# Transformer block with two self-attentions, memory cross-attention and a gated feed-forward

A Trainium2 kernel in Tile, and a series of changes to it. Each change is traced through the code, then its result is given.

The kernel normalises `x`, runs two kinds of self-attention, a gated merge, cross-attention to `mem` and a gated feed-forward with a final norm. Each fp32 operand of a matrix product is split into a high and a low F32R part, and in `prod` TensorE forms three products per pair of operands in PSUM. `feed` interleaves queued `Job` generators with the attention units; the last of them, `last_job`, add `wco` products to the four `xs` tiles and store these in `x_d`. `FeedForward` computes both of its matrix products with the seven block products of `ORDER`: `make` prepares weights `AHEAD` items early, `mm` accumulates, `after` evacuates, and `down` repeats the scheme for the second matrix. Tile generates all semaphores, and the `bufs` of each tag ("wsp", "xs", "xn", "raw", "t1", "t2" and the PSUM tags) bound how many tiles are live at once.

## The inputs

The reference program's inputs, by name, type and shape:

~~~text
x: float32 [1, 1024, 1024]
mem: float32 [1, 256, 1024]
norm_mix_g: float32 [1, 1024]
w_in: float32 [1, 1024, 5120]
lam_q1: float32 [1, 64]
lam_k1: float32 [1, 64]
lam_q2: float32 [1, 64]
lam_k2: float32 [1, 64]
subln_g: float32 [1, 128]
rel_bias: float32 [1, 8, 513]
w_up_a: float32 [1, 512, 1024]
w_up_b: float32 [1, 512, 1024]
w_out: float32 [1, 1024, 1024]
norm_cross_g: float32 [1, 1024]
norm_mem_g: float32 [1, 1024]
w_cq: float32 [1, 1024, 1024]
w_ckv: float32 [1, 1024, 2048]
w_co: float32 [1, 1024, 1024]
norm_ffn_g: float32 [1, 1024]
w_gate_up: float32 [1, 1024, 5632]
w_down: float32 [1, 2816, 1024]
norm_final_g: float32 [1024]
~~~

## The kernel

This version passes the check below. Parts that the changes do not touch are left out, as marked.

~~~python
from contextlib import ExitStack
import numpy as np
import concourse.bass as bass
import concourse.tile as tile
from concourse import mybir
from concourse.masks import make_identity
F32 = mybir.dt.float32
F32R = mybir.dt.float32r
BF16 = mybir.dt.bfloat16
AF = mybir.ActivationFunctionType
ALU = mybir.AluOpType
AX = mybir.AxisListType
P = 128
S = 1024
D = 1024
NT = S // P
KT = D // P
HALF = 512
NMEM = 256
DFF = 2816
FT = DFF // P
EPS = 1e-6
NEG = -1e30
LAM_INIT = 0.2
AHEAD = 4
LAG = 1
F0, FA, FB, W0, W1 = 3, 5.5, 3.8, 0.3, 1.2
BW = (0.5, 0.9, 1.3, 1.3)
def build(tc, x, mem, wqk, wv, wg, wup, wout, wcq, wck, wcv, wco, wgu, wdn,
# ... lines 30 to 33 left out
    cst = ctx.enter_context(tc.tile_pool(name="cst", bufs=1))
    sm = ctx.enter_context(tc.tile_pool(name="sm", bufs=4))
    wp = ctx.enter_context(tc.tile_pool(name="wp", bufs=2))
    t1p = ctx.enter_context(tc.tile_pool(name="t1", bufs=8))
    psctx = ExitStack()
    psum = psctx.enter_context(tc.tile_pool(name="ps", bufs=1, space=bass.MemoryType.PSUM))
    dram = ctx.enter_context(tc.tile_pool(name="dr", bufs=1, space=bass.MemoryType.DRAM))
    ident = cst.tile([P, P], F32, name="ident")
    make_identity(nc, ident)
    mhalf = cst.tile([P, 1], F32, name="mhalf")
    pool.memset(mhalf, -0.5)
    def acc_tile():
        return psum.tile([P, HALF], F32, name="acc", tag="acc", bufs=2)
    def big_tile():
        return psum.tile([P, 2, HALF], F32, name="s", tag="s", bufs=2)
    def tr_tile():
        return psum.tile([P, HALF], F32, name="tr", tag="tr", bufs=1)
    def av_tile():
        return psum.tile([P, HALF], F32, name="av", tag="av", bufs=1)
    def t1_tile(shape):
        return t1p.tile(shape, F32R, name="t1", tag="t1")
    def split(hi, lo, src, hi_eng, lo_eng):
        if hi_eng is act:
            act.copy(out=hi, in_=src)
        elif hi_eng is dve:
            dve.tensor_copy(out=hi, in_=src)
        else:
            pool.tensor_scalar(out=hi, in0=src, scalar1=1.0, scalar2=0.0, op0=ALU.mult, op1=ALU.add)
        lo_eng.tensor_tensor(out=lo, in0=src, in1=hi.bitcast(F32), op=ALU.subtract)
    def unit(src, hi_eng=act):
        raw = wp.tile([P, D], F32, name="raw", tag="raw", bufs=2)
        sp.dma_start(out=raw, in_=src)
        w = wp.tile([P, 2, D], F32R, name="wsp", tag="wsp", bufs=3)
        split(w[:, 0], w[:, 1], raw, hi_eng, dve)
        return w
    def prod(acc, terms):
        n = len(terms)
        for i, (lh, ll, rh, rl) in enumerate(terms):
            pe.matmul(acc, lh, rh, start=(i == 0), stop=False)
            pe.matmul(acc, ll, rh, start=False, stop=False)
            pe.matmul(acc, lh, rl, start=False, stop=(i == n - 1))
    def rstd_of(ss, n):
        ms = sm.tile([P, 1], F32, name="ms")
        pool.tensor_scalar(out=ms, in0=ss, scalar1=1.0 / n, scalar2=EPS, op0=ALU.mult, op1=ALU.add)
        r = sm.tile([P, 1], F32, name="rstd")
        pool.tensor_tensor(out=r, in0=ms, in1=mhalf, op=ALU.pow)
        return r
    def rms(xt, gbc, dst):
        ss = sm.tile([P, 1], F32, name="ss")
        act.activation(dst, xt, AF.Square, accum_out=ss)
        r = rstd_of(ss, D)
        dve.scalar_tensor_tensor(out=dst, in0=xt, scalar=r, in1=gbc, op0=ALU.mult, op1=ALU.mult)
    def norm_T(xt, gbc, xn, dst_of):
        rms(xt, gbc, xn)
        to_T(xn, dst_of)
# ... lines 89 to 97 left out
    class HT:
        def __init__(self, mk):
            self.t = {(g, h, s): mk([P, 4, HALF]) for h in range(2) for g in range(2) for s in range(2)}
        def dst(self, tt):
            h, o = divmod(tt, 4)
            return lambda g: tuple(self.t[g, h, s][:, :, o * P:(o + 1) * P] for s in range(2))
        def mov(self, k, h):
            return [self.t[k // 4, h, s][:, k % 4, :] for s in range(2)]
        def sta(self, k, tt):
            h, o = divmod(tt, 4)
            return [self.t[k // 4, h, s][:, k % 4, o * P:(o + 1) * P] for s in range(2)]
    def proj_T(acc, w, src, h):
        prod(acc, [(w[:, 0, k * P:(k + 1) * P], w[:, 1, k * P:(k + 1) * P], *src.mov(k, h)) for k in range(KT)])
    ya_d = [dram.tile([P, S], F32, name=f"ya{i}") for i in range(4)]
    yb_d = [dram.tile([P, S], F32, name=f"yb{i}") for i in range(4)]
    sg_d = [dram.tile([P, S], F32, name=f"sg{i}") for i in range(16)]
    x_d = [dram.tile([P, 2, D], F32, name=f"xd{i}") for i in range(4)]
    class Feed:
        def __init__(self):
            self.q = []
            self.ahead = []
        def add(self, *jobs):
            self.q.extend(jobs)
        def first(self, *jobs):
            i = 1 if self.q and self.q[0].gen is not None else 0
            self.q[i:i] = jobs
# ... lines 124 to 136 left out
        def fill(self, us):
            while us > 0 and self.q:
                us -= self.step()
        def need(self, *jobs):
            for j in jobs:
                while not j.done:
                    self.step()
        def drain(self):
            while self.q:
                self.step()
    class Job:
        def __init__(self, ws, fn):
            self.ws, self.fn, self.gen, self.done = ws, fn, None, False
        def load(self):
            self.ws.load()
        def run(self):
            return self.fn(self.ws.t)
    class Units:
        def __init__(self, *srcs, hi_eng=act):
            self.srcs, self.t, self.hi_eng = srcs, None, hi_eng
        def load(self):
            if self.t is None:
                self.t = [unit(s, self.hi_eng) for s in self.srcs]
    def prod_steps(acc, terms, us):
        n = len(terms)
        for i, (lh, ll, rh, rl) in enumerate(terms):
            pe.matmul(acc, lh, rh, start=(i == 0), stop=False)
            pe.matmul(acc, ll, rh, start=False, stop=False)
            pe.matmul(acc, lh, rl, start=False, stop=(i == n - 1))
            yield us
    def projT_steps(acc, w, src, h):
        return prod_steps(acc, [(w[:, 0, k * P:(k + 1) * P], w[:, 1, k * P:(k + 1) * P], *src.mov(k, h)) for k in range(KT)], 0.65)
    feed = Feed()
    stage = []
    hT = HT(t1_tile)
    with tc.tile_pool(name="at", bufs=1, reuse_waits="tile") as at:
        stage[:] = [lambda: at.tile([P, HALF], F32, name="gst", tag="gst", bufs=2)]
        def v_jobs(g, nh, dv):
            ws = Units(wv[2 * g], wv[2 * g + 1], hi_eng=pool if g == 0 else act)
            vt = []
            def run(tt):
                def go(w):
                    if tt % 2 == 0:
                        vt.append(at.tile([P, 2, HALF], F32R, name="v", tag="v", bufs=4))
                    acc = acc_tile()
                    terms = [(*hT.sta(k, tt), w[k // 4][:, 0, (k % 4) * 256:(k % 4 + 1) * 256],
                              w[k // 4][:, 1, (k % 4) * 256:(k % 4 + 1) * 256]) for k in range(KT)]
                    yield from prod_steps(acc[:, :256], terms, 0.33)
                    dst = vt[tt // 2][:, tt % 2].rearrange("p (h s d) -> p s h d", s=2, d=dv)
                    split(dst[:, 0], dst[:, 1], acc[:, :256].rearrange("p (h d) -> p h d", d=dv), act, dve)
                return go
            return [Job(ws, run(tt)) for tt in range(NT)], lambda kt: vt[kt // 2][:, kt % 2]
        def gate_job(i, h, ws):
            def go(w):
                acc = acc_tile()
                yield from projT_steps(acc, w[0], hT, h)
                st = stage[0]()
                act.copy(out=st, in_=acc)
                sp.dma_start(out=sg_d[i][:, h * HALF:(h + 1) * HALF], in_=st)
            return Job(ws, go)
        class QK:
            def __init__(self, iq, ik, is_a):
                self.k = None
                self.q = {}
                uk, uq = Units(wqk[ik]), Units(wqk[iq])
                self.jobs = [Job(u, self.go(wh, h, is_a)) for h in range(2) for wh, u in (("k", uk), ("q", uq))]
            def go(self, which, h, is_a):
                def run(w):
                    acc = acc_tile()
                    yield from projT_steps(acc, w[0], hT, h)
                    hs = slice(h * HALF, (h + 1) * HALF)
                    if which == "k":
                        if self.k is None:
                            self.k = at.tile([P, 2, S], F32R, name="kst", tag="kst", bufs=2)
                        m = self.k[:, :, hs]
                    else:
                        qt = self.q[h] = at.tile([P, 4, HALF], F32R, name="qst", tag="qst", bufs=3)
                        m = qt[:, 0:2]
                    sc = 0.125 if which == "q" else 1.0
                    f = at.tile([P, HALF], F32, name="rf", tag="rf", bufs=2)
                    if is_a:
                        z = at.tile([P, HALF], F32, name="r1", tag="r1", bufs=2)
                        act.activation(z, acc, AF.Copy, scale=sc)
                        for b in range(4):
                            src, dst = b * 32, (b ^ 1) * 32
                            sp.dma_start(out=f[dst:dst + 32], in_=z[src:src + 32])
                        pool.tensor_tensor(out=z, in0=z, in1=cs[:, 0, hs], op=ALU.mult)
                        dve.tensor_tensor(out=f, in0=f, in1=cs[:, 1, hs], op=ALU.mult)
                        dve.tensor_tensor(out=f, in0=f, in1=z, op=ALU.add)
                    else:
                        act.activation(f, acc, AF.Copy, scale=sc)
                    act.copy(out=m[0:64, 0], in_=f[0:64])
                    act.copy(out=m[64:128, 1], in_=f[64:128])
                    pool.tensor_tensor(out=m[64:128, 0], in0=f[0:64], in1=m[0:64, 0].bitcast(F32), op=ALU.subtract)
                    dve.tensor_tensor(out=m[0:64, 1], in0=f[64:128], in1=m[64:128, 1].bitcast(F32), op=ALU.subtract)
                    if which == "q":
                        qf = qt.bitcast(F32)
                        sp.dma_start(out=qf[0:64, 2:4], in_=qf[64:128, 0:2])
                        sp.dma_start(out=qf[64:128, 2:4], in_=qf[0:64, 0:2])
# ... lines 236 to 246 left out
        class UnitA:
            def __init__(self, h, b, qk, v, vj):
                self.h, self.b, self.qk, self.v = h, b, qk, v
                self.pre_s = qk.jobs[:2] if b < 4 else qk.jobs
                self.pre_t = vj[:b + 1]
                self.weight = W0 + W1 * (b + 1) / 8
            def s(self):
                b = self.b
                nk = P * (b + 1)
                p = self.p = at.tile([P, 2, S], F32, name="pp", tag="pa", bufs=2)
                nmx = sm.tile([P, 2], F32, name="nmx")
                sums = sm.tile([P, 2], F32, name="sums")
# ... lines 259 to 265 left out
                rs = self.rs = sm.tile([P, 2], F32, name="rs")
                dve.reciprocal(rs, sums)
                coef = sm.tile([P, 1], F32, name="coef")
                dve.scalar_tensor_tensor(out=coef, in0=sums[:, 0:1], scalar=nlam, in1=rs[:, 1:2], op0=ALU.mult, op1=ALU.mult)
                dve.scalar_tensor_tensor(out=p[:, 0, :nk], in0=p[:, 1, :nk], scalar=coef, in1=p[:, 0, :nk], op0=ALU.mult, op1=ALU.add)
            def groups(self):
                return list(range(0, self.b + 1, 4))
            def tr(self, k0):
# ... lines 274 to 278 left out
                pt = self.pt = at.tile([P, 2, HALF], F32R, name="pt", tag="pt", bufs=2)
                split(pt[:, 0, :n * P], pt[:, 1, :n * P], tr[:, :n * P], act, dve)
                return pt
            def avs(self, k0, pt):
# ... lines 283 to 294 left out
                o = self.o = at.tile([P, 2, P], F32, name="o", tag="o", bufs=3)
                act.copy(out=o[:, 0], in_=av[:, P:2 * P])
                dve.tensor_tensor(out=o[:, 1], in0=av[:, 0:P], in1=o[:, 0], op=ALU.add)
                ss = sm.tile([P, 1], F32, name="ssa")
# ... lines 299 to 302 left out
            def end(self):
                if self.b == 0:
                    self.yt[0] = at.tile([P, S], F32, name="yt", tag="yt", bufs=1)
# ... lines 306 to 311 left out
        class UnitB:
            def __init__(self, pair, c, j, qk, v, vj):
                self.pair, self.c, self.j, self.qk, self.v = pair, c, j, qk, v
                self.pre_s = qk.jobs[:2] if j < 2 else qk.jobs
                self.pre_t = vj[:2 * j + 2]
                self.weight = BW[j]
            def s(self):
                c = self.c
                if c == 0 and self.j == 0:
                    bts = self.bt[0] = at.tile([P, 2, 640], F32, name="bt", tag="cs", bufs=1)
# ... lines 322 to 326 left out
                pp = at.tile([P, 2, 640], F32, name="pb", tag="pa", bufs=2)
                for b in (2 * self.j, 2 * self.j + 1):
# ... lines 329 to 335 left out
                    mx = sm.tile([P, 1], F32, name="mx")
                    dve.tensor_tensor(out=pv, in0=sv, in1=bt[:, 640 - nk:].rearrange("p (a b) -> p a b", a=nb), op=ALU.add)
                    dve.tensor_reduce(out=mx, in_=p[:, :nk], axis=AX.X, op=ALU.max, negate=True)
                    sums = sm.tile([P, 1], F32, name="sumb")
                    act.activation(p[:, :nk], p[:, :nk], AF.Exp, bias=mx, accum_out=sums)
                    rs = sm.tile([P, 1], F32, name="rsb")
                    dve.reciprocal(rs, sums)
                    pool.tensor_scalar(out=p[:, :nk], in0=p[:, :nk], scalar1=rs, scalar2=0.0, op0=ALU.mult, op1=ALU.add)
            def groups(self):
                return list(range(self.ps[0][1], 2 * self.j + 2, 2))
            def tr(self, kt):
                j, ps = self.j, self.ps
                tr = tr_tile()
                pt = at.tile([P, 2, HALF], F32R, name="pt", tag="pt", bufs=2)
# ... lines 350 to 360 left out
            def avs(self, kt, pt):
# ... lines 362 to 373 left out
                if c == 0 and j == 0:
                    self.yt[0] = at.tile([P, S], F32, name="yt", tag="yt", bufs=1)
                yt = self.yt[0]
                o = at.tile([P, 256], F32, name="o", tag="o", bufs=3)
                act.copy(out=o[0:64], in_=av[64:128, :256])
                dve.tensor_tensor(out=yt[c * 64:c * 64 + 64, j * 256:(j + 1) * 256], in0=av[0:64, :256], in1=o[0:64], op=ALU.add)
            def end(self):
                if self.c == 1 and self.j == 3:
                    sp.dma_start(out=yb_d[self.pair], in_=self.yt[0])
# ... lines 383 to 400 left out
        gbc = at.tile([P, D], F32, name="gbc", tag="yt", bufs=1)
        for tt in range(NT):
            xt = at.tile([P, 2, D], F32, name="xt", tag=("pa", "qst")[tt % 2], bufs=(2, 3)[tt % 2])
# ... lines 404 to 412 left out
        lv = at.tile([P, 4, 64], F32, name="lv", tag="o", bufs=3)
        sp.dma_start(out=lv.rearrange("p a b -> p (a b)"), in_=lamv.partition_broadcast(P))
        lp = at.tile([P, 2, 64], F32, name="lp", tag="o", bufs=3)
        ls = cst.tile([P, 2], F32, name="ls")
# ... lines 417 to 419 left out
        nlam = cst.tile([P, 1], F32, name="nlam")
        dve.tensor_tensor(out=nlam, in0=ls[:, 1:2], in1=ls[:, 0:1], op=ALU.subtract)
        dve.tensor_scalar(out=nlam, in0=nlam, scalar1=-LAM_INIT, scalar2=None, op0=ALU.add)
        g08 = cst.tile([P, P], F32, name="g08")
        sp.dma_start(out=g08, in_=subln_g.partition_broadcast(P))
        pool.tensor_scalar(out=g08, in0=g08, scalar1=1.0 - LAM_INIT, scalar2=0.0, op0=ALU.mult, op1=ALU.add)
        cs = at.tile([P, 2, S], F32, name="cs", tag="cs", bufs=1)
# ... lines 427 to 434 left out
        def flush():
            nonlocal pend
            if pend:
                un, g, pt = pend
                pend = None
                un.avs(g, pt)
                if g == un.groups()[-1]:
                    ended.append((step, un))
        step = 0
        def ends(age):
            while ended and step - ended[0][0] >= age:
                ended.pop(0)[1].end()
# ... lines 447 to 470 left out
    with tc.tile_pool(name="late", bufs=1, reuse_waits="tile") as lt:
        def t2_tile(shape):
            return lt.tile(shape, F32R, name="t2", tag="t2", bufs=8)
        stage[:] = [lambda: lt.tile([P, HALF], F32, name="gst", tag="xs", bufs=4)]
        def row_tile(name="xn"):
            return lt.tile([P, D], F32, name=name, tag="xn", bufs=3)
        def gain_tile(g):
            t = row_tile("gbc")
            sp.dma_start(out=t, in_=g.partition_broadcast(P))
            return t
# ... lines 481 to 489 left out
        for c in range(8):
            w = unit(wup[c])
            sgt = lt.tile([P, 2, S], F32, name="sgt", tag="xs", bufs=4)
# ... lines 493 to 508 left out
        for i in range(4):
            t = lt.tile([P, 2, D], F32, name="xs", tag="xs", bufs=4)
            sp.dma_start(out=t, in_=x[i * 256:(i + 1) * 256, :].rearrange("(a p) d -> p a d", p=P))
            xs.append(t)
        def xrow(tt):
            return xs[tt // 2][:, tt % 2]
        alt = [lambda: big_tile()[:, 0]]
        cnt = [0]
        def out_acc():
            cnt[0] += 1
            return alt[cnt[0] % len(alt)]()
        def out_steps(sta, ws, n, cc, tt):
            acc = out_acc()
            yield from prod_steps(acc, [(*sta(k, tt), ws[k // 2][:, 0, (k % 2) * HALF:(k % 2 + 1) * HALF],
                                         ws[k // 2][:, 1, (k % 2) * HALF:(k % 2 + 1) * HALF]) for k in range(n)], 0.65)
            xr = xrow(tt)[:, cc * HALF:(cc + 1) * HALF]
            dve.tensor_tensor(out=xr, in0=xr, in1=acc, op=ALU.add)
        def add_out(*a):
            for _ in out_steps(*a):
                pass
        mT, kT, vm = [], [], []
        def mem_norm():
            gm = gain_tile(g_mem)
            mT.extend(t1_tile([P, 8, NMEM]) for _ in range(2))
            for mt in range(2):
                t = row_tile("memt")
                sp.dma_start(out=t, in_=mem[mt * P:(mt + 1) * P, :])
                norm_T(t, gm, row_tile(), lambda g: tuple(mT[s][:, g * 4:(g + 1) * 4, mt * P:(mt + 1) * P] for s in range(2)))
        def ck_job(c):
            def go(w):
                w = w[0]
                if c == 0:
                    kT.extend(t1_tile([P, 8, NMEM]) for _ in range(2))
                acc = acc_tile()
                yield from prod_steps(acc[:, :NMEM], [(w[:, 0, k * P:(k + 1) * P], w[:, 1, k * P:(k + 1) * P], mT[0][:, k], mT[1][:, k])
                                                      for k in range(KT)], 0.33)
                split(kT[0][:, c], kT[1][:, c], acc[:, :NMEM], act, dve)
            return Job(Units(wck[c]), go)
        vps = {}
        def cv_job(cc, kg):
            def go(w):
                w = w[0]
# ... lines 551 to 568 left out
        for kh in range(2):
            for cc in range(2):
# ... lines 571 to 578 left out
                for tt in range(NT):
                    add_out(lambda k, t: [mg[kh * 4 + k][:, s, t * P:(t + 1) * P] for s in range(2)], ws, 4, cc, tt)
                    if kh == 1 and cc == 1:
                        xn[tt] = row_tile()
                        rms(xrow(tt), gbc, xn[tt])
                        feed.fill(2.6)
                        if tt:
                            to_T(xn[tt - 1], h2.dst(tt - 1))
        feed.add(*(cv_job(cc, kg) for cc in range(2) for kg in range(4)))
        feed.fill(5)
        to_T(xn[NT - 1], h2.dst(NT - 1))
        feed.drain()
        qs, os_ = {}, {}
        def q_job(h, hh, dt):
            def go(w):
# ... lines 594 to 599 left out
                dve.scalar_tensor_tensor(out=q[:, 1, dt], in0=acc, scalar=0.0625, in1=q[:, 0, dt].bitcast(F32),
                                         op0=ALU.mult, op1=ALU.subtract)
            return Job(Units(wcq[h * 2 + dt]), go)
        def o_sta(h):
            return lambda k, t: [os_[h + k // 2, t // 4][:, s, k % 2, (t % 4) * P:(t % 4 + 1) * P] for s in range(2)]
        def co_job(h, cc):
            def go(w):
                for tt in range(NT):
                    yield from out_steps(o_sta(h), w, 2, cc, tt)
            return Job(Units(wco[h * 2 + cc]), go)
        class UnitX:
            def __init__(self, h, hh):
                self.h, self.hh = h, hh
            def s(self):
# ... lines 614 to 616 left out
                for i in range(4):
                    ts = slice(i * P, (i + 1) * P)
                    prod(sq[:, i], [(q[:, 0, dt, ts], q[:, 1, dt, ts], kT[0][:, h * 2 + dt], kT[1][:, h * 2 + dt]) for dt in range(2)])
                mx = sm.tile([P, 4], F32, name="mx4")
                dve.tensor_reduce(out=mx, in_=sq, axis=AX.X, op=ALU.max, negate=True)
                p = self.p = lt.tile([P, 4, NMEM], F32, name="pc", tag="xn", bufs=3)
                sums = sm.tile([P, 4], F32, name="sum4")
                for i in range(4):
                    act.activation(p[:, i], sq[:, i], AF.Exp, bias=mx[:, i:i + 1], accum_out=sums[:, i:i + 1])
                rs = sm.tile([P, 4], F32, name="rs4")
                dve.reciprocal(rs, sums)
                for i in range(4):
                    pool.tensor_scalar(out=p[:, i], in0=p[:, i], scalar1=rs[:, i:i + 1], scalar2=0.0, op0=ALU.mult, op1=ALU.add)
            def t(self):
                h, p = self.h, self.p
                o = os_[h, self.hh] = t1_tile([P, 2, 2, HALF])
                pts = []
                for kt in range(2):
                    tr = tr_tile()
                    for i in range(4):
                        pe.transpose(out=tr[:, i * P:(i + 1) * P], in_=p[:, i, kt * P:(kt + 1) * P], identity=ident)
                    pt = lt.tile([P, 2, HALF], F32R, name="ptc", tag="xn", bufs=3)
                    split(pt[:, 0], pt[:, 1], tr, act, dve)
                    pts.append(pt)
                    feed.fill(1.3)
                for dt in range(2):
                    av = av_tile()
                    c0 = h * 256 + dt * P
                    prod(av, [(vm[0][:, kt, c0:c0 + P], vm[1][:, kt, c0:c0 + P], pts[kt][:, 0], pts[kt][:, 1]) for kt in range(2)])
                    split(o[:, 0, dt], o[:, 1, dt], av, act, dve)
                    feed.fill(1.3)
        alt[:] = [acc_tile]
        Q = {(h, hh): [q_job(h, hh, dt) for dt in range(2)] for h in range(4) for hh in range(2)}
        W = {h: [co_job(h, cc) for cc in range(2)] for h in range(2)}
        feed.add(*Q[0, 0])
        feed.drain()
        todo = []
        hq = {}
        def norms(n):
            while len(todo) > n:
                t, xn = todo.pop(0)
                half, o = divmod(t, 4)
                for g in range(2):
                    ps = (tr_tile if g == 0 else av_tile)()
                    for i in range(4):
                        k = g * 4 + i
                        pe.transpose(out=ps[:, i * P:(i + 1) * P], in_=xn[:, k * P:(k + 1) * P], identity=ident)
                    if o == 0:
                        hq[g, half] = lt.tile([P, 4, HALF], F32, name="hq", tag="t2", bufs=8)
                    (act.copy if g == 0 else dve.tensor_copy)(
                        out=hq[g, half][:, :, o * P:(o + 1) * P], in_=ps.rearrange("p (a b) -> p a b", a=4))
        def last_job(hh, cc):
            def go(w):
                for tt in range(hh * 4, hh * 4 + 4):
                    yield from out_steps(o_sta(2), w, 4, cc, tt)
                    if cc == 1:
                        norms(1)
                        xn = row_tile()
                        rms(xrow(tt), gbc, xn)
                        if tt % 2:
                            sp.dma_start(out=x_d[tt // 2], in_=xs[tt // 2])
                        todo.append((tt, xn))
                    else:
                        norms(0)
            return Job(Units(wco[4 + cc], wco[6 + cc]), go)
        for h in range(4):
            u0, u1 = UnitX(h, 0), UnitX(h, 1)
# ... lines 684 to 686 left out
            feed.add(*Q[h, 1])
            feed.fill(26 if 0 < h < 3 else 6)
            if 0 < h < 3:
                feed.need(*W[h - 1])
            u0.t()
            feed.need(*Q[h, 1])
            u1.s()
            if h < 3:
                feed.add(*Q[h + 1, 0])
                feed.fill(6)
            else:
                feed.add(last_job(0, 0))
                feed.fill(8)
            u1.t()
            feed.drain()
        gbc = gain_tile(g_ffn)
        jobs = [last_job(0, 1), last_job(1, 0), last_job(1, 1)]
        feed.add(*jobs)
        feed.need(*jobs[:2])
        tiles = {
            "hidden": lambda name, n: t1p.tile([P, 2, 2, HALF], F32R, name=name, tag="t1") if n in (5, 6, 7, 3) else
            lt.tile([P, 2, 2, HALF], F32R, name=name, tag="t2", bufs=8),
            "combo": lambda name: wp.tile([P, 2, 2, HALF], F32R, name=name, tag="wsp", bufs=3),
            "pair": lambda name: lt.tile([P, 2, D], F32, name=name, tag="xs", bufs=4),
            "four": lambda name: lt.tile([P, 4, HALF], F32, name=name, tag="t2", bufs=8),
            "row": lambda name: lt.tile([P, 2, HALF], F32, name=name, tag="xn", bufs=3),
            "sum": lambda name: wp.tile([P, 2, HALF], F32, name=name, tag="raw", bufs=2),
        }
        ff = FeedForward(tc, tiles, cst, dram, hq, x_d, wgu, wdn, g_final, mhalf, out)
        ff.before()
        feed.drain()
        norms(0)
        psctx.close()
        ff.run()
    ctx.close()
class FeedForward:
    ORDER = (1, 2, 6, 5, 7, 3, 4)
    BANK = {1: "a", 6: "a", 7: "a", 4: "a", 2: "d", 5: "c", 3: "c"}
    FIRST = (1, 2, 5)
    def __init__(self, tc, tiles, cst, dram, hq, x_d, wgu, wdn, g_final, mhalf, out):
        self.tc, self.tiles, self.cst = tc, tiles, cst
        self.hq, self.x_d, self.wgu, self.wdn = hq, x_d, wgu, wdn
        self.g_final, self.mhalf, self.out = g_final, mhalf, out
        nc = tc.nc
        self.pe, self.act, self.dve, self.pool, self.sp = nc.tensor, nc.scalar, nc.vector, nc.gpsimd, nc.sync
        self.a_d, self.s_d, self.w_d = ([dram.tile([P, 4, HALF], F32, name=f"{n}{j}") for j in range(FT // 2)]
                                        for n in ("ad", "sd", "wd"))
        self.T = {}
    def bank(self):
        return self.fps.tile([P, HALF], F32, name="bk", tag="bk", bufs=8)
    def split(self, hi, lo, src):
        self.act.copy(out=hi, in_=src)
        self.dve.tensor_tensor(out=lo, in0=src, in1=hi.bitcast(F32), op=ALU.subtract)
    def prod(self, acc, l, r, start, stop, onto):
        mm = self.pe.matmul
        mm(acc, l[0], r[0], start=start, stop=False, skip_group_check=onto)
        mm(acc, l[1], r[0], start=False, stop=False, skip_group_check=onto)
        mm(acc, l[0], r[1], start=False, stop=stop, skip_group_check=onto)
    def quad(self, k, half):
        return self.hq[k // 4, half][:, k % 4:k % 4 + 2]
    def put(self, n, i, src):
        t = self.T[n, i] = self.tiles["hidden"]("T", n)
        self.split(t[:, 0], t[:, 1], src)
    def mov_early(self):
        for i in (0, 2):
            self.put(1, i, self.quad(i, 0))
        for i in (0, 2):
            self.put(2, i, self.quad(i + 4, 0))
    def mov_late(self):
        dve, pool, sub, quad = self.dve, self.pool, ALU.subtract, self.quad
        for i in (0, 2):
            b11, b12, b22 = quad(i, 0), quad(i, 1), quad(i + 4, 1)
            dve.tensor_tensor(out=b11, in0=b12, in1=b11, op=sub)
            self.put(5, i, b11)
            dve.tensor_tensor(out=b11, in0=b22, in1=b11, op=sub)
            self.put(6, i, b11)
            pool.tensor_tensor(out=b12, in0=b22, in1=b12, op=sub)
        for i in (0, 2):
            b21 = quad(i + 4, 0)
            pool.tensor_tensor(out=b21, in0=b21, in1=quad(i, 0), op=sub)
            self.put(7, i, quad(i, 1))
        for i in (0, 2):
            self.put(3, i, quad(i + 4, 1))
        for i in (0, 2):
            self.put(4, i, quad(i + 4, 0))
    class Pair:
        def __init__(self, ff, f):
            self.ff, self.f = ff, f
        def load(self):
            self.raw = self.ff.tiles["pair"]("fr")
            for i in range(2):
                self.ff.sp.dma_start(out=self.raw[:, i], in_=self.ff.wgu[self.f + i])
            self.bk = {}
            self.w = {}
        def make(self, n, w, s1):
            (a11, a12), (a21, a22) = ([self.raw[:, i, :HALF], self.raw[:, i, HALF:]] for i in range(2))
            pool, sub = self.ff.pool, ALU.subtract
            if n == 6:
                self.s1 = s1
                pool.tensor_tensor(out=s1, in0=a21, in1=a22, op=ALU.add)
                pool.tensor_tensor(out=a21, in0=a11, in1=a21, op=sub)
                pool.tensor_tensor(out=a11, in0=s1, in1=a11, op=sub)
            if n == 3:
                pool.tensor_tensor(out=a12, in0=a12, in1=a11, op=sub)
            src = {1: a11, 2: a12, 6: a11, 7: a21, 3: a12, 4: a22}[n] if n != 5 else self.s1
            self.w[n] = w
            self.ff.split(w[:, 0], w[:, 1], src)
        def mm(self, n):
            ff = self.ff
            b = ff.BANK[n]
            first = n in ff.FIRST
            if first:
                self.bk[b] = ff.bank()
            w = self.w[n]
            for i in range(4):
                t = ff.T[n, i // 2 * 2]
                ff.prod(self.bk[b], [w[:, s, i * P:(i + 1) * P] for s in range(2)], [t[:, s, i % 2] for s in range(2)],
                        first and i == 0, i == 3, not first)
        def read(self, n):
            ff = self.ff
            acc = self.bk[ff.BANK[n]]
            if n == 1:
                self.r = [ff.tiles["sum" if self.f >= FT else "row"]("r"), None]
            elif n == 5:
                self.r[1] = ff.tiles["row"]("r")
            to = {1: (0, 0), 2: (0, 0), 6: (0, 1), 3: (0, 1), 5: (1, 1), 7: (1, 1)}.get(n)
            if to:
                r = self.r[to[0]][:, to[1]]
                if n in (1, 6, 5):
                    ff.act.copy(out=r, in_=acc)
                else:
                    ff.dve.tensor_tensor(out=r, in0=r, in1=acc, op=ALU.add)
    class Tile2:
        def __init__(self, ff, f):
            self.ff, self.f = ff, f
            self.g, self.u = ff.Pair(ff, f), ff.Pair(ff, FT + f)
            self.w = {}
        def make(self, p, n):
            o = 0 if p is self.g else 1
            if o == 0:
                self.w[n] = self.ff.tiles["combo"]("w")
                if n == 6:
                    self.s1 = self.ff.tiles["sum"]("s1")
            p.make(n, self.w[n][:, o], self.s1[:, o] if n == 6 else None)
        def items(self, ns):
            return [(self, p, n) for n in ns for p in (self.g, self.u)]
        def after(self, p, n):
            p.read(n)
            g, u, ff = self.g, self.u, self.ff
            act, dve, pool, sp = ff.act, ff.dve, ff.pool, ff.sp
            if p is g:
                if n == 1:
                    self.down_weights()
                elif n == 7:
                    act.activation(g.r[1][:, 1], g.r[1][:, 1], AF.Silu)
                elif n == 3:
                    act.activation(g.r[0], g.r[0], AF.Silu)
                elif n == 4:
                    act.activation(g.r[1][:, 0], g.bk["a"], AF.Silu)
            elif n == 3:
                pool.tensor_tensor(out=g.r[0], in0=g.r[0], in1=u.r[0], op=ALU.mult)
                sp.dma_start(out=ff.a_d[self.f // 2][:, 0:2], in_=g.r[0])
            elif n == 4:
                pool.tensor_tensor(out=g.r[1][:, 1], in0=g.r[1][:, 1], in1=u.r[1][:, 1], op=ALU.mult)
                dve.tensor_tensor(out=g.r[1][:, 0], in0=u.bk["a"], in1=g.r[1][:, 0], op=ALU.mult)
                sp.dma_start(out=ff.a_d[self.f // 2][:, 2:4], in_=g.r[1])
                t = ff.tiles["four"]("s")
                (a11, a21), (a12, a22) = ([r[:, 0], r[:, 1]] for r in g.r)
                pool.tensor_tensor(out=t[:, 2], in0=a11, in1=a21, op=ALU.subtract)
                dve.tensor_tensor(out=t[:, 0], in0=a21, in1=a22, op=ALU.add)
                dve.tensor_tensor(out=t[:, 1], in0=t[:, 0], in1=a11, op=ALU.subtract)
                dve.tensor_tensor(out=t[:, 3], in0=a12, in1=t[:, 1], op=ALU.subtract)
                sp.dma_start(out=ff.s_d[self.f // 2], in_=t)
        def down_weights(self):
            ff, j = self.ff, self.f // 2
            pool, sp, sub = ff.pool, ff.sp, ALU.subtract
            w = ff.tiles["four"]("dw")
            for i in range(2):
                sp.dma_start(out=w[:, 2 * i:2 * i + 2], in_=ff.wdn[i * (FT // 2) + j].rearrange("p (a b) -> p a b", a=2))
            b11, b21, b12, b22 = (w[:, i] for i in range(4))
            pool.tensor_tensor(out=b11, in0=b12, in1=b11, op=sub)
# ... lines 868 to 870 left out
            sp.dma_start(out=ff.w_d[j], in_=w)
    def make(self, i):
        if i < len(self.items):
            for k in (i, i + 4):
                q = self.items[min(k, len(self.items) - 1)][1]
                if q not in self.loaded:
                    q.load()
                    self.loaded.append(q)
            t, p, n = self.items[i]
            t.make(p, n)
    def before(self):
        tiles = [self.Tile2(self, f) for f in range(0, FT, 2)]
        self.items = []
        for ns, ts in ((self.ORDER[:2], tiles[:2]), (self.ORDER[2:], tiles[:2]), (self.ORDER, tiles[2:])):
            for t in ts:
                self.items += t.items(ns)
        self.loaded = []
        self.mov_early()
        for i in range(2):
            self.make(i)
    def run(self):
        with self.tc.tile_pool(name="fps", bufs=1, space=bass.MemoryType.PSUM, reuse_waits="tile") as self.fps:
            later = []
            self.steps = [(n, j) for n in self.ORDER for j in range(FT // 2)]
            self.raws, self.ops = {}, {}
            for i in range(2, AHEAD):
                self.make(i)
            for i, (t, p, n) in enumerate(self.items):
                if i == 1:
                    self.mov_late()
                self.make(i + AHEAD)
                if i == len(self.items) - 9:
                    for k in range(4):
                        self.down_load(k)
                if i == len(self.items) - 2:
                    self.down_make(0)
                p.mm(n)
                if i < 8 and t is self.items[4][0]:
                    later.append((t, p, n))
                else:
                    t.after(p, n)
                if n == 4 and p is t.u:
                    while later:
                        t, p, n = later.pop(0)
                        t.after(p, n)
            self.down()
    def operands(self, n, j):
        a, s, w, n2 = self.a_d[j], self.s_d[j], self.w_d[j], FT // 2
        lo, hi = slice(0, HALF), slice(HALF, D)
        return {1: (a[:, 0], self.wdn[j][:, lo]), 2: (a[:, 2], self.wdn[j][:, hi]),
                6: (s[:, 1], w[:, 3]), 5: (s[:, 0], w[:, 0]), 7: (s[:, 2], w[:, 2]),
                3: (s[:, 3], self.wdn[n2 + j][:, hi]), 4: (a[:, 3], w[:, 1])}[n]
    def down_load(self, i):
        if i < len(self.steps):
            self.raws[i] = self.tiles["four"]("dr")[:, 0:2]
            for o, src in enumerate(self.operands(*self.steps[i])):
                self.sp.dma_start(out=self.raws[i][:, o], in_=src)
    def down_make(self, i):
        if i < len(self.steps):
            t = self.tiles["combo"]("do")
            self.split(t[:, 0], t[:, 1], self.raws[i])
            self.ops[i] = t[:, 0], t[:, 1]
    def down(self):
        act, dve, pool, sp = self.act, self.dve, self.pool, self.sp
        LOADS, MADE = 8, 2
        for i in range(4, LOADS):
            self.down_load(i)
        self.down_make(1)
        xs = []
        sf = self.cst.tile([P, NT, 2], F32, name="sf")
        bks = {}
        fin = []
        def finish(row, o):
            for c in range(2):
                self.tc.keep_in_program_order(dve.scalar_tensor_tensor(
                    out=o[:, c], in0=xs[row][:, c], scalar=sf[:, row, 1:2], in1=gbc[:, c], op0=ALU.mult, op1=ALU.mult))
                sp.dma_start(out=self.out[row * P:(row + 1) * P, c * HALF:(c + 1) * HALF], in_=o[:, c])
        for i, (n, j) in enumerate(self.steps):
            self.down_load(i + LOADS)
            self.down_make(i + MADE)
            if i == 4:
                for x_d in self.x_d:
                    t = self.tiles["pair"]("xr")
                    sp.dma_start(out=t, in_=x_d)
                    xs += [t[:, k].rearrange("p (a b) -> p a b", a=2) for k in range(2)]
                gbc = self.tiles["row"]("gbc")
                sp.dma_start(out=gbc, in_=self.g_final.partition_broadcast(P).rearrange("p (a b) -> p a b", a=2))
            b = "a" if self.BANK[n] == "a" else "c"
            first = n in self.FIRST
            if first and j == 0:
                bks[b] = [self.bank() for _ in range(4)]
            hi, lo = self.ops.pop(i)
            for tt in range(4):
                ts = slice(tt * P, (tt + 1) * P)
                self.prod(bks[b][tt], (hi[:, 0, ts], lo[:, 0, ts]), (hi[:, 1], lo[:, 1]), first and j == 0,
                          j == FT // 2 - 1, not first)
            if j < FT // 2 - 1:
                continue
            for tt in range(4):
                half, c = {1: (0, 0), 2: (0, 0), 6: (0, 1), 5: (1, 1), 7: (1, 1), 3: (0, 1), 4: (1, 0)}[n]
                row = half * 4 + tt
                dve.tensor_tensor(out=xs[row][:, c], in0=xs[row][:, c], in1=bks[b][tt], op=ALU.add)
                if n in (3, 4):
                    o = self.tiles["row"]("fin")
                    for cc in range(2):
                        act.activation(o[:, cc], xs[row][:, cc], AF.Square, accum_out=sf[:, row, cc:cc + 1])
                    s0, s1 = sf[:, row, 0:1], sf[:, row, 1:2]
                    pool.tensor_tensor(out=s1, in0=s0, in1=s1, op=ALU.add)
                    pool.tensor_scalar(out=s1, in0=s1, scalar1=1.0 / D, scalar2=EPS, op0=ALU.mult, op1=ALU.add)
                    pool.tensor_tensor(out=s1, in0=s1, in1=self.mhalf, op=ALU.pow)
                    fin.append((row, o))
                    if tt:
                        finish(*fin[-2])
                    if tt == 3:
                        finish(*fin[-1])
def _cols(w, n=128):
    k, c = w.shape
    return np.ascontiguousarray(w.reshape(k // P, P, c // n, n).transpose(2, 1, 0, 3).reshape(c // n, P, -1))
def _rows(w):
    k, c = w.shape
    return np.ascontiguousarray(w.reshape(k // 256, 2, P, c // HALF, HALF).transpose(3, 0, 2, 1, 4).reshape(-1, P, D))
def _rope():
    pw = (10000.0 ** (np.arange(0, 64, 2) / 64)).astype(np.float32)
    inv = np.float32(1.0) / pw
    ang = (np.arange(S, dtype=np.float32)[:, None] * inv[None, :]).astype(np.float64)
    c, s = np.cos(ang).T.astype(np.float32), np.sin(ang).T.astype(np.float32)
    return np.ascontiguousarray(np.stack([np.concatenate([c, c, c, c]), np.concatenate([-s, s, -s, s])]))
def kernel(**inputs):
    import concourse.bacc as _bacc
    from concourse.bass_utils import run_bass_kernel_spmd as _run
    a = {k: np.asarray(v) for k, v in inputs.items()}
    w_in = a["w_in"][0]
    wv = np.concatenate([w_in[:, 1024:1536], w_in[:, 2560:3072]], axis=1)
    wv = _cols(wv, 256).reshape(4, P, 2, D).transpose(0, 2, 1, 3).reshape(8, P, D)
    idx = np.clip(np.arange(P)[:, None] - np.arange(640)[None, :] + 512, -256, 256) + 256
    arrays = {
        "x": a["x"][0], "mem": a["mem"][0],
# ... lines 1008 to 1024 left out
    }
    arrays = {f"in_{k}": np.ascontiguousarray(v) for k, v in arrays.items()}
    nc = _bacc.Bacc("TRN2", target_bir_lowering=False, num_devices=1)
    args = [nc.dram_tensor(k, v.shape, F32, kind="ExternalInput").ap() for k, v in arrays.items()]
    args.append(nc.dram_tensor("out_0_dram", (S, D), F32, kind="ExternalOutput").ap())
# ... lines 1030 to 1034 left out
~~~

## The check

Each version is built for the chip and then run in the instruction-level simulator with its race detector on. The run must end, and the outputs must be finite and agree with the reference within bounds. A version can fail by a data race (a PSUM bank conflict among them), a semaphore race, a deadlock, NaN or inf, wrong values, a read of memory that it has not written, or a refusal by the build. The simulator fills memory that was never written with NaN and refuses most reads of bytes that still belong to an earlier tile. Tile gives a tile its slot at its first write; tiles of one tag take their slots in the order in which the code first writes them, while other ready work may be reordered; a deadlock over slots is found when the kernel is built.

## Change 1, to the kernel above

~~~diff
--- before.py
+++ after.py
@@ -932,7 +932,7 @@
             self.ops[i] = t[:, 0], t[:, 1]
     def down(self):
         act, dve, pool, sp = self.act, self.dve, self.pool, self.sp
-        LOADS, MADE = 8, 2
+        LOADS, MADE, LAST = 8, 2, 5
         for i in range(4, LOADS):
             self.down_load(i)
         self.down_make(1)
@@ -940,12 +940,40 @@
         sf = self.cst.tile([P, NT, 2], F32, name="sf")
         bks = {}
         fin = []
-        def finish(row, o):
+        def finish(row):
             for c in range(2):
                 self.tc.keep_in_program_order(dve.scalar_tensor_tensor(
-                    out=o[:, c], in0=xs[row][:, c], scalar=sf[:, row, 1:2], in1=gbc[:, c], op0=ALU.mult, op1=ALU.mult))
-                sp.dma_start(out=self.out[row * P:(row + 1) * P, c * HALF:(c + 1) * HALF], in_=o[:, c])
+                    out=xs[row][:, c], in0=xs[row][:, c], scalar=sf[:, row, 1:2], in1=gbc[:, c], op0=ALU.mult, op1=ALU.mult))
+                sp.dma_start(out=self.out[row * P:(row + 1) * P, c * HALF:(c + 1) * HALF], in_=xs[row][:, c])
+        def squares(row, c):
+            o = self.tiles["sum"]("fin")
+            act.activation(o[:, c], xs[row][:, c], AF.Square, accum_out=sf[:, row, c:c + 1])
+        def add(n, tt):
+            b = "a" if self.BANK[n] == "a" else "c"
+            half, c = {1: (0, 0), 2: (0, 0), 6: (0, 1), 5: (1, 1), 7: (1, 1), 3: (0, 1), 4: (1, 0)}[n]
+            row = half * 4 + tt
+            dve.tensor_tensor(out=xs[row][:, c], in0=xs[row][:, c], in1=bks[b][tt], op=ALU.add)
+            if n in (2, 7, 3, 4):
+                squares(row, c)
+            if n in (3, 4):
+                s0, s1 = sf[:, row, 0:1], sf[:, row, 1:2]
+                pool.tensor_tensor(out=s1, in0=s0, in1=s1, op=ALU.add)
+                pool.tensor_scalar(out=s1, in0=s1, scalar1=1.0 / D, scalar2=EPS, op0=ALU.mult, op1=ALU.add)
+                pool.tensor_tensor(out=s1, in0=s1, in1=self.mhalf, op=ALU.pow)
+                fin.append(row)
+                if tt:
+                    finish(fin[-2])
+                if tt == 3:
+                    finish(fin[-1])
+        def mm(n, j, tt):
+            bk = bks["a" if self.BANK[n] == "a" else "c"][tt]
+            hi, lo = self.ops[self.ORDER.index(n) * (FT // 2) + j]
+            ts = slice(tt * P, (tt + 1) * P)
+            first = n in self.FIRST
+            self.prod(bk, (hi[:, 0, ts], lo[:, 0, ts]), (hi[:, 1], lo[:, 1]), first and j == 0, j == FT // 2 - 1, not first)
         for i, (n, j) in enumerate(self.steps):
+            if i >= len(self.steps) - LAST:
+                break
             self.down_load(i + LOADS)
             self.down_make(i + MADE)
             if i == 4:
@@ -955,34 +983,19 @@
                     xs += [t[:, k].rearrange("p (a b) -> p a b", a=2) for k in range(2)]
                 gbc = self.tiles["row"]("gbc")
                 sp.dma_start(out=gbc, in_=self.g_final.partition_broadcast(P).rearrange("p (a b) -> p a b", a=2))
-            b = "a" if self.BANK[n] == "a" else "c"
-            first = n in self.FIRST
-            if first and j == 0:
-                bks[b] = [self.bank() for _ in range(4)]
-            hi, lo = self.ops.pop(i)
+            if n in self.FIRST and j == 0:
+                bks["a" if self.BANK[n] == "a" else "c"] = [self.bank() for _ in range(4)]
             for tt in range(4):
-                ts = slice(tt * P, (tt + 1) * P)
-                self.prod(bks[b][tt], (hi[:, 0, ts], lo[:, 0, ts]), (hi[:, 1], lo[:, 1]), first and j == 0,
-                          j == FT // 2 - 1, not first)
-            if j < FT // 2 - 1:
-                continue
-            for tt in range(4):
-                half, c = {1: (0, 0), 2: (0, 0), 6: (0, 1), 5: (1, 1), 7: (1, 1), 3: (0, 1), 4: (1, 0)}[n]
-                row = half * 4 + tt
-                dve.tensor_tensor(out=xs[row][:, c], in0=xs[row][:, c], in1=bks[b][tt], op=ALU.add)
-                if n in (3, 4):
-                    o = self.tiles["row"]("fin")
-                    for cc in range(2):
-                        act.activation(o[:, cc], xs[row][:, cc], AF.Square, accum_out=sf[:, row, cc:cc + 1])
-                    s0, s1 = sf[:, row, 0:1], sf[:, row, 1:2]
-                    pool.tensor_tensor(out=s1, in0=s0, in1=s1, op=ALU.add)
-                    pool.tensor_scalar(out=s1, in0=s1, scalar1=1.0 / D, scalar2=EPS, op0=ALU.mult, op1=ALU.add)
-                    pool.tensor_tensor(out=s1, in0=s1, in1=self.mhalf, op=ALU.pow)
-                    fin.append((row, o))
-                    if tt:
-                        finish(*fin[-2])
-                    if tt == 3:
-                        finish(*fin[-1])
+                mm(n, j, tt)
+            if j == FT // 2 - 1:
+                for tt in range(4):
+                    add(n, tt)
+        for k in range(i + MADE, len(self.steps)):
+            self.down_make(k)
+        for tt in range(4):
+            for n, j in self.steps[i:]:
+                mm(n, j, tt)
+            add(n, tt)
 def _cols(w, n=128):
     k, c = w.shape
     return np.ascontiguousarray(w.reshape(k // P, P, c // n, n).transpose(2, 1, 0, 3).reshape(c // n, P, -1))
~~~

The change reorders the last five steps of `down` so that each `tt` runs all its remaining products before its `add`, and computes squares per column half and the final scaling in `xs`. Two things are to be checked: whether three "wsp" slots can hold every `do` tile the reordered matmuls need, and whether both `sf` columns of a row hold finished sums of squares when `add` combines them.

`self.steps` has 7 × 11 = 77 entries, so the loop breaks at `i` = 72 with `do` tiles 72 and 73 made, and the `for k` loop adds 74 to 76. Tag "wsp" has three slots: 72, 73 and 74 hold them, and 75 waits for the four reads of 72. In code order the product of step 75 for `tt` = 0 precedes the reads of 72 for `tt` = 1 to 3. Those reads write other banks of `bks["a"]` and need neither tile 75 nor an `add`. They are ready work and go ahead, 72 and then 73 are released, and 75 and 76 get slots. Each bank still receives its products in step order.

`squares` is called for `n` = 2, 7, 3 and 4. Rows 0 to 3 complete column 0 at 2 and column 1 at 3; rows 4 to 7 complete column 1 at 7 and column 0 at 4. `pool` combines at 3 and 4, after both `accum_out` writes of the row, and `finish` overwrites `xs[row]` after that.

Verdict: it passes the check.

Result: the version passed the check.

## Change 2, to the kernel above

~~~diff
--- before.py
+++ after.py
@@ -700,9 +700,8 @@
             u1.t()
             feed.drain()
         gbc = gain_tile(g_ffn)
-        jobs = [last_job(0, 1), last_job(1, 0), last_job(1, 1)]
-        feed.add(*jobs)
-        feed.need(*jobs[:2])
+        feed.add(last_job(0, 1), last_job(1, 0))
+        feed.drain()
         tiles = {
             "hidden": lambda name, n: t1p.tile([P, 2, 2, HALF], F32R, name=name, tag="t1") if n in (5, 6, 7, 3) else
             lt.tile([P, 2, 2, HALF], F32R, name=name, tag="t2", bufs=8),
@@ -714,6 +713,7 @@
         }
         ff = FeedForward(tc, tiles, cst, dram, hq, x_d, wgu, wdn, g_final, mhalf, out)
         ff.before()
+        feed.add(last_job(1, 1))
         feed.drain()
         norms(0)
         psctx.close()
@@ -886,33 +886,16 @@
                 self.items += t.items(ns)
         self.loaded = []
         self.mov_early()
-        for i in range(2):
+        for i in range(AHEAD):
             self.make(i)
     def run(self):
         with self.tc.tile_pool(name="fps", bufs=1, space=bass.MemoryType.PSUM, reuse_waits="tile") as self.fps:
-            later = []
-            self.steps = [(n, j) for n in self.ORDER for j in range(FT // 2)]
-            self.raws, self.ops = {}, {}
-            for i in range(2, AHEAD):
-                self.make(i)
             for i, (t, p, n) in enumerate(self.items):
                 if i == 1:
                     self.mov_late()
                 self.make(i + AHEAD)
-                if i == len(self.items) - 9:
-                    for k in range(4):
-                        self.down_load(k)
-                if i == len(self.items) - 2:
-                    self.down_make(0)
                 p.mm(n)
-                if i < 8 and t is self.items[4][0]:
-                    later.append((t, p, n))
-                else:
-                    t.after(p, n)
-                if n == 4 and p is t.u:
-                    while later:
-                        t, p, n = later.pop(0)
-                        t.after(p, n)
+                t.after(p, n)
             self.down()
     def operands(self, n, j):
         a, s, w, n2 = self.a_d[j], self.s_d[j], self.w_d[j], FT // 2
@@ -920,22 +903,25 @@
         return {1: (a[:, 0], self.wdn[j][:, lo]), 2: (a[:, 2], self.wdn[j][:, hi]),
                 6: (s[:, 1], w[:, 3]), 5: (s[:, 0], w[:, 0]), 7: (s[:, 2], w[:, 2]),
                 3: (s[:, 3], self.wdn[n2 + j][:, hi]), 4: (a[:, 3], w[:, 1])}[n]
-    def down_load(self, i):
-        if i < len(self.steps):
-            self.raws[i] = self.tiles["four"]("dr")[:, 0:2]
-            for o, src in enumerate(self.operands(*self.steps[i])):
-                self.sp.dma_start(out=self.raws[i][:, o], in_=src)
-    def down_make(self, i):
-        if i < len(self.steps):
-            t = self.tiles["combo"]("do")
-            self.split(t[:, 0], t[:, 1], self.raws[i])
-            self.ops[i] = t[:, 0], t[:, 1]
     def down(self):
         act, dve, pool, sp = self.act, self.dve, self.pool, self.sp
+        steps = [(n, j) for n in self.ORDER for j in range(FT // 2)]
+        raws, ops = {}, {}
+        def load(i):
+            if i < len(steps):
+                raws[i] = self.tiles["four"]("dr")[:, 0:2]
+                for o, src in enumerate(self.operands(*steps[i])):
+                    sp.dma_start(out=raws[i][:, o], in_=src)
+        def make(i):
+            if i < len(steps):
+                t = self.tiles["combo"]("do")
+                self.split(t[:, 0], t[:, 1], raws[i])
+                ops[i] = t[:, 0], t[:, 1]
         LOADS, MADE = 8, 2
-        for i in range(4, LOADS):
-            self.down_load(i)
-        self.down_make(1)
+        for i in range(LOADS):
+            load(i)
+        for i in range(MADE):
+            make(i)
         xs = []
         sf = self.cst.tile([P, NT, 2], F32, name="sf")
         bks = {}
@@ -945,9 +931,9 @@
                 self.tc.keep_in_program_order(dve.scalar_tensor_tensor(
                     out=o[:, c], in0=xs[row][:, c], scalar=sf[:, row, 1:2], in1=gbc[:, c], op0=ALU.mult, op1=ALU.mult))
                 sp.dma_start(out=self.out[row * P:(row + 1) * P, c * HALF:(c + 1) * HALF], in_=o[:, c])
-        for i, (n, j) in enumerate(self.steps):
-            self.down_load(i + LOADS)
-            self.down_make(i + MADE)
+        for i, (n, j) in enumerate(steps):
+            load(i + LOADS)
+            make(i + MADE)
             if i == 4:
                 for x_d in self.x_d:
                     t = self.tiles["pair"]("xr")
@@ -959,7 +945,7 @@
             first = n in self.FIRST
             if first and j == 0:
                 bks[b] = [self.bank() for _ in range(4)]
-            hi, lo = self.ops.pop(i)
+            hi, lo = ops.pop(i)
             for tt in range(4):
                 ts = slice(tt * P, (tt + 1) * P)
                 self.prod(bks[b][tt], (hi[:, 0, ts], lo[:, 0, ts]), (hi[:, 1], lo[:, 1]), first and j == 0,
~~~

The change queues `last_job(1, 1)` after `ff.before()`, makes all `AHEAD` items there, runs every `after` at once, and moves the down loads into `down`. Two things are to be checked: whether the `wco` units of `last_job(1, 1)` can get "wsp" slots beside the `combo` tiles already made, and whether three "xn" slots cover the `r` tiles of the first two `Tile2` objects.

The new `last_job(1, 1)` is created after `ff.before()`, whose four `make` calls write two `combo` tiles, for `n` = 1 and 2. Tag "wsp" has three slots: the unit of `wco[5]` takes the third and that of `wco[7]` waits. Every `acc` needs both units through `ws[k // 2]`. Rows 4 and 5 start, hold both "acc" slots and stop at `k` = 2; rows 6 and 7 get no `acc`, so the `wco[5]` unit stays in use. Both `combo` tiles wait for the `u` half, split from the `fr` of the first `u` pair. That `fr` needs an "xs" slot; the four are held by the two `g` pairs, not finished until `n` = 4, and by `xs[2]` and `xs[3]`, which wait for `last_job(1, 1)`. The circle is closed.

In "xn", immediate `after` calls give three slots to `g.r[0]` of both `Tile2` objects and the first `g.r[1]`, leaving none for the first `u.r[1]`. This second fault comes later: that `u` pair never gets its `fr`.

Verdict: it deadlocks.

Result: the version deadlocked.

~~~text
DeadlockException: Deadlock detected!
Tile fr_10529 (needed by I-10530, InstDMACopy from kernel.py::778) is waiting for a slot of tag 'xs' of pool 'late' (bufs=4); all of that tag's slots are held by fr_10520, fr_10523, xs_7671, xs_7673.
Tile wsp_10549 (needed by I-10550, InstTensorCopy from kernel.py::57) is waiting for a slot of tag 'wsp' (without tag= or offset=, a tile's tag is its name) of pool 'wp' (bufs=3); all of that tag's slots are held by w_10526, w_10537, wsp_10544.
Tile acc_10597 (needed by I-10598, InstMatmult from kernel.py::163) is waiting for a slot of tag 'acc' (without tag= or offset=, a tile's tag is its name) of pool 'ps' (bufs=2); all of that tag's slots are held by acc_10552, acc_10574.
If the tiles on a line above must be live at the same time, raise bufs= for their tag or give some of them another tag.
[cut]
~~~

## Change 3, to the kernel above

This one passes the check and is taken as given; a later change starts from it.

~~~diff
--- before.py
+++ after.py
@@ -886,24 +886,17 @@
                 self.items += t.items(ns)
         self.loaded = []
         self.mov_early()
-        for i in range(2):
+        for i in range(AHEAD):
             self.make(i)
     def run(self):
         with self.tc.tile_pool(name="fps", bufs=1, space=bass.MemoryType.PSUM, reuse_waits="tile") as self.fps:
             later = []
-            self.steps = [(n, j) for n in self.ORDER for j in range(FT // 2)]
-            self.raws, self.ops = {}, {}
             for i in range(2, AHEAD):
                 self.make(i)
             for i, (t, p, n) in enumerate(self.items):
                 if i == 1:
                     self.mov_late()
                 self.make(i + AHEAD)
-                if i == len(self.items) - 9:
-                    for k in range(4):
-                        self.down_load(k)
-                if i == len(self.items) - 2:
-                    self.down_make(0)
                 p.mm(n)
                 if i < 8 and t is self.items[4][0]:
                     later.append((t, p, n))
@@ -920,22 +913,25 @@
         return {1: (a[:, 0], self.wdn[j][:, lo]), 2: (a[:, 2], self.wdn[j][:, hi]),
                 6: (s[:, 1], w[:, 3]), 5: (s[:, 0], w[:, 0]), 7: (s[:, 2], w[:, 2]),
                 3: (s[:, 3], self.wdn[n2 + j][:, hi]), 4: (a[:, 3], w[:, 1])}[n]
-    def down_load(self, i):
-        if i < len(self.steps):
-            self.raws[i] = self.tiles["four"]("dr")[:, 0:2]
-            for o, src in enumerate(self.operands(*self.steps[i])):
-                self.sp.dma_start(out=self.raws[i][:, o], in_=src)
-    def down_make(self, i):
-        if i < len(self.steps):
-            t = self.tiles["combo"]("do")
-            self.split(t[:, 0], t[:, 1], self.raws[i])
-            self.ops[i] = t[:, 0], t[:, 1]
     def down(self):
         act, dve, pool, sp = self.act, self.dve, self.pool, self.sp
+        steps = [(n, j) for n in self.ORDER for j in range(FT // 2)]
+        raws, ops = {}, {}
+        def load(i):
+            if i < len(steps):
+                raws[i] = self.tiles["four"]("dr")[:, 0:2]
+                for o, src in enumerate(self.operands(*steps[i])):
+                    sp.dma_start(out=raws[i][:, o], in_=src)
+        def make(i):
+            if i < len(steps):
+                t = self.tiles["combo"]("do")
+                self.split(t[:, 0], t[:, 1], raws[i])
+                ops[i] = t[:, 0], t[:, 1]
         LOADS, MADE = 8, 2
-        for i in range(4, LOADS):
-            self.down_load(i)
-        self.down_make(1)
+        for i in range(LOADS):
+            load(i)
+        for i in range(MADE):
+            make(i)
         xs = []
         sf = self.cst.tile([P, NT, 2], F32, name="sf")
         bks = {}
@@ -945,9 +941,9 @@
                 self.tc.keep_in_program_order(dve.scalar_tensor_tensor(
                     out=o[:, c], in0=xs[row][:, c], scalar=sf[:, row, 1:2], in1=gbc[:, c], op0=ALU.mult, op1=ALU.mult))
                 sp.dma_start(out=self.out[row * P:(row + 1) * P, c * HALF:(c + 1) * HALF], in_=o[:, c])
-        for i, (n, j) in enumerate(self.steps):
-            self.down_load(i + LOADS)
-            self.down_make(i + MADE)
+        for i, (n, j) in enumerate(steps):
+            load(i + LOADS)
+            make(i + MADE)
             if i == 4:
                 for x_d in self.x_d:
                     t = self.tiles["pair"]("xr")
@@ -959,7 +955,7 @@
             first = n in self.FIRST
             if first and j == 0:
                 bks[b] = [self.bank() for _ in range(4)]
-            hi, lo = self.ops.pop(i)
+            hi, lo = ops.pop(i)
             for tt in range(4):
                 ts = slice(tt * P, (tt + 1) * P)
                 self.prod(bks[b][tt], (hi[:, 0, ts], lo[:, 0, ts]), (hi[:, 1], lo[:, 1]), first and j == 0,
~~~

## Change 4, on top of change 3

~~~diff
--- before.py
+++ after.py
@@ -886,7 +886,7 @@
                 self.items += t.items(ns)
         self.loaded = []
         self.mov_early()
-        for i in range(AHEAD):
+        for i in range(2):
             self.make(i)
     def run(self):
         with self.tc.tile_pool(name="fps", bufs=1, space=bass.MemoryType.PSUM, reuse_waits="tile") as self.fps:
~~~

The change makes two items instead of `AHEAD` in `before`, leaving the others to the loop in `run`. Two things are to be checked: whether every item's `combo` weights are made exactly once before its `mm`, and whether the "wsp" and "xs" slots taken in `before` leave the queued `last_job(1, 1)` able to finish.

Eleven `Tile2` objects with 14 items each give 154 items. `before` makes items 0 and 1, `for i in range(2, AHEAD)` in `run` makes 2 and 3, and `self.make(i + AHEAD)` makes 4 to 153, where `if i < len(self.items)` stops it. Every index occurs once, ahead of its `p.mm(n)`. A `g` item takes a new `combo` tile and the `u` item fills its second half. At an even `i` the live tiles are those of items `i`, `i + 2` and `i + 4`, which is three for three "wsp" slots.

`make(0)` writes a single `combo` tile in `before`. With the two units of `last_job(1, 1)` that makes three "wsp" tiles, which fit in either order. `before` also asks for four `fr` tiles. The two `g` pairs take the slots of `xs[0]` and `xs[1]`, already stored by `last_job(0, 1)`; the two `u` pairs wait for `xs[2]` and `xs[3]`. The queued job reads none of these `fr` tiles. It finishes, stores `x_d[2]` and `x_d[3]`, and frees both slots, after which the `u` half is split.

Verdict: it passes the check.

Result: the version passed the check.

## Change 5, on top of change 1

~~~diff
--- before.py
+++ after.py
@@ -927,7 +927,7 @@
                 self.sp.dma_start(out=self.raws[i][:, o], in_=src)
     def down_make(self, i):
         if i < len(self.steps):
-            t = self.tiles["combo"]("do")
+            t = self.tiles["combo"]("do") if i < len(self.steps) - 4 else self.tiles["hidden"]("do", 5)
             self.split(t[:, 0], t[:, 1], self.raws[i])
             self.ops[i] = t[:, 0], t[:, 1]
     def down(self):
~~~

The change takes the `do` tiles of the last four down steps from the "hidden" tiles of tag "t1" instead of the `combo` tiles. Two things are to be checked: whether the "t1" slots are released by their earlier `T` tiles before these splits write them, and whether the `do` tiles left in "wsp" fit its three slots under the reordered matmuls.

`len(self.steps) - 4` is 73, so steps 73 to 76 call `self.tiles["hidden"]("do", 5)`, and `n` = 5 selects `t1p` with tag "t1" and eight slots. `mov_late` puts two `T` tiles each for `n` = 5, 6, 7 and 3, which fills all eight. After their own splits, their only readers are the `mm` calls of the `run` loop, the last at `n` = 3 of the last `Tile2`. Those matmuls use `combo` weights made in that loop and need no `do` tile, so every `T` is released. Four `do` tiles of the same shape and type then take four of eight slots, and each split waits for the release.

Steps 0 to 72 stay in "wsp". In the loop the tiles of `i`, `i + 1` and `i + 2` are live, three for three slots; tile 72, made at `i` = 70, takes the slot that 69 returned. After the break at 72 the reordered products read tile 72 from "wsp" and 73 to 76 from "t1". All five are resident together, so no split waits for a later matmul.

Verdict: it passes the check.

Result: the version passed the check.
